# A change to a kernel

A Trainium2 kernel in Tile. Each change is traced through the code before it is run; then its result is given, and at the end why.

## The inputs

From the reference program:

~~~python
D_MODEL = 1024
BATCH = 1
SEQ = 256
DEPTH = 2
HEAD_DIM = 64
Q_BLOCK = 128
NORM_EPS = 1e-6
RWKV_HEADS = 8
RWKV_WIDTH = RWKV_HEADS * HEAD_DIM
RWKV_DECAY_RANK = 64
RWKV_ICLR_RANK = 64
RWKV_GATE_RANK = 128
RWKV_GN_EPS = 64e-5
NSA_Q_HEADS = 8
NSA_KV_GROUPS = 2
NSA_CMP_LEN = 32
NSA_CMP_STRIDE = 16
NSA_CMP_HIDDEN = 256
NSA_SEL_BLOCK = 64
NSA_SEL_TOPN = 16
NSA_WINDOW = 512
NSA_FORCE_SCORE = 1e9
SWA_Q_HEADS = 8
SWA_KV_HEADS = 2
SWA_WINDOW = 128
REL_BUCKETS = 32
REL_MAX_DIST = 128
PEER_HEADS = 8
PEER_NKEYS = 128
PEER_EXPERTS = PEER_NKEYS * PEER_NKEYS
PEER_QDIM = 256
PEER_TOPK = 16
PEER_TOK_BLOCK = 128
RWKV_SPLITS = (RWKV_WIDTH, RWKV_WIDTH, RWKV_WIDTH, RWKV_DECAY_RANK, RWKV_ICLR_RANK, RWKV_GATE_RANK)
NSA_SPLITS = (NSA_Q_HEADS * HEAD_DIM,) + (NSA_KV_GROUPS * HEAD_DIM,) * 6 + (NSA_Q_HEADS * 3,)
SWA_SPLITS = (SWA_Q_HEADS * HEAD_DIM, SWA_KV_HEADS * HEAD_DIM, SWA_KV_HEADS * HEAD_DIM)
GATE_SPLITS = (D_MODEL, D_MODEL, D_MODEL)
~~~

## The kernel

This version passes the check below. Parts that the changes do not touch are left out, as marked.

~~~python
from contextlib import ExitStack
import numpy as np
import concourse.bass as bass
from concourse import mybir
F32 = mybir.dt.float32
F32R = mybir.dt.float32r
BF16 = mybir.dt.bfloat16
F16 = mybir.dt.float16
I32 = mybir.dt.int32
U32 = mybir.dt.uint32
AF = mybir.ActivationFunctionType
OP = mybir.AluOpType
AX = mybir.AxisListType
PSUM = bass.MemoryType.PSUM
P = 128
T = 256
D = 1024
L = 2
H = 8
NB = 128
DECAY = 0.6065306597126334
NEG = -1e30
NOSYNC = mybir.DependencyInfo(mybir.DependencyClass.NoSync, mybir.DependencyReason.DATA)
GS = 32768.0
TC_COLS = 408
CAND = ((0, 1, 16), (1, 1, 8), (2, 2, 5), (4, 4, 3), (8, 8, 1))
NCAND = sum(n * w for _, n, w in CAND)
SPLIT = 48
AHEAD = 100
HOLD = 4
APT = 3
BMP = (1,)
BT = 3
RAW = 3
POOL = (0, 2)
TICK = 7
SWITCH = 16
LAG = 1
ORDER = "rsrrrsrrcsrcrrrnrccrcsrcrrscrncsrrrgnrrrnaagSaSaSSagSgSaggSnggggSagSSnSaagaaaSgSgmSSSamamaSSaagSggSgggggSSmgmmgmmmmmmmmmmmmmmmmmm"
PACE_R, PACE_G = 1.5, 1.8
C_MASK = 0
C_LEV = C_MASK + 3 * P
C_PERM = C_LEV + 32
C_REV = C_PERM + P
C_ONE = C_REV + P
C_CMP = C_ONE + 2
C_SEL = C_CMP + 32
C_BLK = C_SEL + 60
C_ROW = C_BLK + 8
C_END = C_ROW + 48
PV_LN1, PV_LN2, PV_MU, PV_W0, PV_A0, PV_KK, PV_KA, PV_PE, PV_RK = 0, 8, 16, 30, 34, 38, 42, 46, 78
PV_END = 110
def _bucket(n):
    n = np.maximum(n, 0)
    nf = np.maximum(n, 16).astype(np.float32)
    large = 16 + (np.log(nf / np.float32(16)) / np.float32(np.log(8.0)) * np.float32(16)).astype(np.int32)
    return np.where(n < 16, n, np.minimum(large, 31))
def backward(v):
    ap = [list(d) for d in v.ap]
    step, n = ap[-1]
    ap[-1] = [-step, n]
    return bass.AP(tensor=v.tensor, offset=v.offset + step * (n - 1), ap=ap)
def constants():
    f = np.float32
    c = np.zeros((P, C_END), f)
    i = np.arange(P)
    for n in range(3):
        c[:, C_MASK + n * P:C_MASK + (n + 1) * P] = i[:, None] < i[None, :] + (n != 1)
    c[:, C_LEV:C_PERM] = i[:, None] % 64 // 16 == np.arange(32) // 16 * 2 + 1
    c[:, C_PERM:C_PERM + P] = (i[:, None] + 64) % P == i[None, :]
    c[:, C_ONE:C_ONE + 2] = i[:, None] // 64 == np.arange(2)
    t = i[::-1, None, None] + P * np.arange(2)[None, :, None]
    ok = (16 * np.arange(16)[None, None, :] + 31 <= t) & (np.arange(16) < 15)
    c[:, C_CMP:C_CMP + 32] = np.where(ok, 0, NEG).reshape(P, 32)
    c[:, C_SEL:C_BLK] = (i[:, None] // 64 == np.arange(60) // 30) & (i[:, None] % 32 == np.arange(60) % 30)
    c[:, C_REV:C_ONE] = np.eye(P)[::-1]
    c[:, C_BLK:C_ROW] = i[:, None] // 16 == np.arange(8)[None]
    first = np.concatenate([[0], np.cumsum(np.concatenate([[w] * n for _, n, w in CAND]))])[:16]
    c[:, C_ROW:C_ROW + 16] = first
    c[:, C_ROW + 16:C_ROW + 32] = np.diff(first, prepend=0)
    c[:, C_ROW + 32:C_END] = np.arange(16)
    hot = np.zeros((34, 384), f)
    dist = 255 - np.arange(384)
    b = _bucket(dist)
    for m in range(384):
        if dist[m] >= 0:
            hot[b[m], m] = 1
        else:
            hot[32, m] = 1
        if dist[m] >= 128:
            hot[33, m] = 1
    ext = np.zeros((2, 16), f)
    ext[0] = NEG
    ext[1, 8:] = NEG
    return c, hot, ext, np.tile(i.astype(f), (P, 1))
def layout(a):
    def cols(w, idx):
        n = len(idx) // P
        w = w[:, :, idx].reshape(L, 8, P, n, P)
        return w.transpose(0, 3, 2, 1, 4)
    r = np.arange
    o = 1792
    pair = np.concatenate([np.concatenate([r(64 * i, 64 * i + 64), r(256 + 64 * i, 320 + 64 * i)]) for i in range(4)])
    seq = [r(1536, 1664), r(1664, 1792)]
    for i in range(4):
        seq += [r(512 + i * P, 640 + i * P), r(i * P, 128 + i * P), r(1024 + i * P, 1152 + i * P)]
    kc, vc, ks, vs, kw, vw = [o + 512 + n * P + r(P) for n in range(6)]
    seq += [kc, vc, o + pair, ks, kw]
    s = o + 1304
    seq += [s + pair, s + 512 + r(P)]
    g = s + 768
    seq += [g + 1024 + r(D), g + 2048 + r(D), g + r(D)]
    w_in = a["w_in"]
    wa = cols(w_in, np.concatenate(seq))
    tcol = np.concatenate([vs, vw, s + 640 + r(P), o + 1280 + r(24)])
    wt = w_in[:, :, tcol].reshape(L, 4, 2, P, TC_COLS).transpose(0, 1, 3, 2, 4)
    def br(w, rows):
        return w[:, rows].reshape(L, 4, P, 4, 256).transpose(0, 3, 2, 1, 4)
    wbr = np.stack([br(a["w_br_b"], pair), br(a["w_br_c"], pair), br(a["w_br_a"], r(512))], 1)
    pv = np.zeros((L, P, PV_END), np.float32)
    colv = lambda v: v.reshape(L, -1, P).transpose(0, 2, 1)
    mu = a["rwkv_mu"][:, np.concatenate(seq[:14])]
    for at, v in ((PV_LN1, a["ln1_w"]), (PV_LN2, a["ln2_w"]), (PV_MU, mu), (PV_W0, a["rwkv_w0"]),
                  (PV_A0, a["rwkv_a0"]), (PV_KK, a["rwkv_k_k"]), (PV_KA, a["rwkv_k_a"])):
        v = colv(v)
        pv[:, :, at:at + v.shape[2]] = v
    for n, name in enumerate(("nsa_pe_k", "nsa_pe_v")):
        pv[:, :, PV_PE + 16 * n:PV_PE + 16 * n + 16] = a[name].reshape(L, 16, P).transpose(0, 2, 1)
    rk = a["rwkv_r_k"]
    for h in range(H):
        at = PV_RK + (h // 2) * 8 + h
        pv[:, 64 * (h % 2):64 * (h % 2) + 64, at] = rk[:, h]
    w1 = np.stack([a["nsa_ck_w1"], a["nsa_cv_w1"]], 1)
    w1 = w1.reshape(L, 2, 4, 4, P, 256).transpose(0, 1, 2, 4, 3, 5)
    w2 = np.stack([a["nsa_ck_w2"], a["nsa_cv_w2"]], 1).reshape(L, 2, 2, P, 64).transpose(0, 3, 1, 2, 4)
    c, hot, ext, iota = constants()
    d = dict(
        x=a["x"].reshape(2, P, D),
        wa=wa, wt=wt, wbr=wbr,
        wo=a["w_out"].reshape(L, 8, P, D),
        wq=cols(a["peer_wq"], r(2048)),
        ut=a["peer_u"].reshape(L, NB, P, 8, P).transpose(0, 1, 4, 3, 2),
        v=a["peer_v"].reshape(L, NB, P, D),
        subk=a["peer_subkeys"].reshape(L, 16, P, P).transpose(0, 3, 1, 2),
        pv=pv,
        wa2=np.concatenate([a["rwkv_w2"], a["rwkv_a2"]], 1),
        g2=a["rwkv_g2"],
        lnwb=np.stack([a["rwkv_ln_w"], a["rwkv_ln_b"]], 1),
        sink=a["swa_sinks"],
        cw1=w1, cw2=w2,
        lnf=a["lnf_w"].reshape(1, D),
        rel=a["rel_bias"],
        cst=c, eye=np.eye(P, dtype=np.float32), hot=hot, ext=ext, iota=iota,
    )
    return {k: np.ascontiguousarray(v) for k, v in d.items()}
class Pace:
    def __init__(self, gen, rate):
        self.gen, self.rate, self.left = gen, rate, 0.0
    def __call__(self, n):
        if n is None:
# ... lines 161 to 174 left out
class Kernel:
    def __init__(self, ctx, tc, I, out, layers=L):
        self.tc, self.nc, self.I, self.out = tc, tc.nc, I, out
        self.layers = layers
        self.third, self.deep, self.turn, self.hold, self.next = None, False, 0, 0, []
        nc = self.nc
        self.cp = ctx.enter_context(tc.tile_pool(name="cp", bufs=1))
        self.ring = ctx.enter_context(tc.tile_pool(name="ring", bufs=2))
        self.ps = ctx.enter_context(tc.tile_pool(name="ps", bufs=2, space=PSUM))
        self.dram = ctx.enter_context(tc.tile_pool(name="dram", bufs=1, space=bass.MemoryType.DRAM))
        x = self.load_x(I["x"], 2)
        self.ident = self.cp.tile([P, P], F32, name="ident")
        nc.sync.dma_start(self.ident, I["eye"])
        self.pvt = self.cp.tile([P, PV_END], F32, tag="pvt", name="pvt")
        nc.sync.dma_start(self.pvt, I["pv"][0])
        self.neghalf = self.cp.tile([P, 1], F32, name="neghalf")
        nc.gpsimd.memset(self.neghalf, -0.5)
        self.cst = self.cp.tile([P, C_END], F32, name="cst")
        self.ss = self.cp.tile([P, 2, 4], F32, name="ss")
# ... lines 194 to 197 left out
        self.xd = [self.dram.tile([2, P, D], F32, name=f"xd{i}") for i in range(2)]
        for l in range(layers):
            with ExitStack() as ctx:
                self.mixer(l, ctx.enter_context(tc.tile_pool(name=f"mix{l}", bufs=1)))
            self.peer(l)
    def load_x(self, src, parts=1):
        x = []
        n = D // parts
        for t in range(2):
            xt = self.ring.tile([P, D], F32, tag="xt", name="xt")
            for h in range(parts):
                s = slice(h * n, (h + 1) * n)
                self.nc.sync.dma_start(xt[:, s], src[t][:, s])
            x.append(xt)
        return x
    def load(self, src):
        raw = self.ring.tile([P, D], F32, tag="raw", name="raw", bufs=RAW)
        n = 1
        for s in src.shape[1:]:
            n *= s
        v = raw[:, :n]
        if len(src.shape) == 3:
            v = v.rearrange("p (a b) -> p a b", a=src.shape[1])
        self.nc.sync.dma_start(v, src)
        return v
    def load_split(self, src, tiles=None):
        v = self.load(src)
        out = []
        self.turn = (self.turn + 1) % 3
        third = self.turn == 2
        for n, tag in enumerate(("hi", "lo")):
            if tiles or (third and self.third):
                t = (tiles or self.third)[n]
            else:
                t = self.ring.tile([P, D], F32R, tag="xt" if third and self.deep else tag, name=tag)
            n = 1
            for s in v.shape[1:]:
                n *= s
            t = t[:, :n]
            if len(v.shape) == 3:
                t = t.rearrange("p (a b) -> p a b", a=v.shape[1])
            out.append(t)
        with self.tc.high_priority(offset=AHEAD):
            done = self.split(v, *out)
        if self.hold and not tiles:
            self.hold -= 1
            for ins, last in zip(done, self.last):
                self.order(last, ins)
        return out
    def order(self, *seq):
        for a, b in zip(seq, seq[1:]):
            self.tc.add_manual_dep(b.ins, a.ins.name, NOSYNC, reason="issue order")
    def ready(self, srcs, tiles):
        self.next = [self.load_split(s, tiles[2 * n:2 * n + 2]) for n, s in enumerate(srcs)]
    def split(self, src, hi, lo):
        return self.nc.scalar.copy(hi, src), self.nc.vector.tensor_tensor(lo, src, hi.bitcast(F32), op=OP.subtract)
    def mm3(self, p, l, r, first, last):
        mm = self.nc.tensor.matmul
        return [mm(p, lhsT=l[0], rhs=r[0], start=first, stop=False),
                mm(p, lhsT=l[0], rhs=r[1], start=False, stop=False),
                mm(p, lhsT=l[1], rhs=r[0], start=False, stop=last)]
    def pt(self, shape, tag, name=None):
        bufs = {"mm": 2, "sm": 2, "sc": 2, "tp": 1, "po": 1}[tag]
        return self.ps.tile(shape, F32, tag=tag, name=name or tag, bufs=bufs)
    def bias_setup(self):
        nc, I, p = self.nc, self.I, self.mp
        self.bd = self.dram.tile([16, 384], F32, name="bd")
        tab = p.tile([34, 16], F32, name="tab")
        nc.sync.dma_start(tab[0:32], I["rel"])
        nc.sync.dma_start(tab[32:34], I["ext"])
        t2 = lambda: p.tile([P, 2, T], F32, tag="btile", name="btile", bufs=BT).rearrange("p a b -> p (a b)")
        hot = t2()[0:34, 0:384]
# ... lines 270 to 274 left out
        nc.sync.dma_start(self.bd, b)
    def sumsq(self, x, t, h, junk):
        s = slice(h * 512, (h + 1) * 512)
        return self.nc.scalar.activation(junk, x[t][:, s], AF.Square, accum_out=self.ss[:, t, h:h + 1])
    def rstd(self, t):
        nc, r = self.nc, self.ss[:, t, 2:3]
        ins = nc.vector.tensor_scalar(r, self.ss[:, t, 0:1], self.ss[:, t, 1:2], D * 1e-6, op0=OP.add, op1=OP.add)
        nc.gpsimd.tensor_tensor(r, r, self.neghalf, op=OP.pow)
        return r, ins
    def norm_part(self, x, t):
        nc = self.nc
        if t == 0:
            self.nps = [self.pt([P, 2, T], tag) for tag in ("mm", "mm", "sm", "sm")]
        diag = self.cp.tile([P, P], F32, tag="diag", name="diag", bufs=2)
        r, first = self.rstd(t)
        scale = nc.vector.tensor_scalar(diag, self.ident, r, D ** 0.5, op0=OP.mult, op1=OP.mult)
        return first, scale, [
            nc.tensor.matmul(self.nps[k % 4][:, k // 4, t * P:(t + 1) * P], lhsT=x[t][:, k * P:(k + 1) * P], rhs=diag,
                             start=True, stop=True) for k in range(8)]
    def norm_t(self, ln):
        nc, ps = self.nc, self.nps
        zh = self.cp.tile([P, 8, T], F32R, tag="zh", name="zh")
        zl = self.cp.tile([P, 8, T], F32R, tag="zl", name="zl")
# ... lines 298 to 309 left out
        return zh, zl
    def proj(self, src, z, tag="mm"):
        w = self.next.pop(0) if self.next else self.load_split(src)
        p = self.pt([P, T], tag)
        for k in range(8):
            self.mm3(p, (w[0][:, k], w[1][:, k]), (z[0][:, k], z[1][:, k]), k == 0, k == 7)
        return p
    def mixer(self, l, mp):
        nc, I, cst = self.nc, self.I, self.cst
# ... lines 319 to 324 left out
        self.nkeys = mp.tile([P, 16 + 2 * T], F32, name="nkeys")
# ... lines 326 to 333 left out
    def rwkv_in(self, wa):
        nc, I, cst, mp, pv, z, l = self.nc, self.I, self.cst, self.mp, self.pv, self.z, self.l
        act, dve, pe = nc.scalar, nc.vector, nc.tensor
        small = mp.tile([P, 26], F32, name="small")
# ... lines 338 to 342 left out
        wa2 = mp.tile([P, 512], F32, tag="wa2", name="wa2")
        def shifted(c, dst):
            p = self.proj(wa[c], z, "sc" if c < 2 else "mm")
            act.activation(dst, p, AF.Copy, scale=omm[:, c:c + 1])
            dve.scalar_tensor_tensor(dst[:, 1:], p[:, :T - 1], pv[:, PV_MU + c:PV_MU + c + 1], dst[:, 1:],
                                     op0=OP.mult, op1=OP.add)
        zwa = mp.tile([P, T], F32, tag="zwa", name="zwa")
# ... lines 350 to 354 left out
        sg = mp.tile([P, T], F32, name="sg")
# ... lines 356 to 359 left out
        s0sc = mp.tile([P, 4], F32, name="s0sc")
        vt = [mp.tile([P, 512], F32, name=f"vt{t}") for t in range(2)]
        bt = mp.tile([P, 512], F32, tag="bt", name="bt")
        kt = mp.tile([P, 512], F32, name="kt")
        LT = mp.tile([P, 16, P], F32, tag="LT", name="LT")
        TQ = mp.tile([P, 2, 16, P], F32, tag="TQ", name="TQ")
        bk1 = mp.tile([P, 4, 2, P], F32, tag="bk1", name="bk1")
        AR1 = mp.tile([P, 4, 2, P], F32, name="AR1")
        bonus = mp.tile([P, 2, H], F32, name="bonus")
        mask = cst[:, C_MASK:C_MASK + 3 * P].rearrange("p (a t) -> p a t", a=3)
        GMF0 = mp.tile([P, 8, 3, P], F32, tag="GMF", name="GMF")
        def stage_a(i):
            big = mp.tile([P, 12, T], F32, tag="big", name="big", bufs=2)
# ... lines 373 to 405 left out
            nrm = mp.tile([P, 2, 2], F32, tag="nrm", name="nrm", bufs=2)
# ... lines 407 to 454 left out
        def half(t):
            us = slice(8 * t, 8 * t + 8)
            tmp = TQ[:, 1, us].rearrange("p u (b j) -> p u b j", b=8)
            bm = cst[:, C_BLK:C_BLK + 8][:, None, :, None].to_broadcast([P, 8, 8, 16])
            dve.tensor_tensor(tmp, LT[:, us].rearrange("p u (b j) -> p u b j", b=8), bm, op=OP.mult)
            dve.tensor_reduce(dg[:, us], tmp.rearrange("p u b j -> p u j b"), axis=AX.X, op=OP.add)
        dg = mp.tile([P, 16, 16], F32, tag="dg", name="dg")
# ... lines 462 to 473 left out
    def rwkv_scan(self):
        nc, cst, mp = self.nc, self.cst, self.mp
        act, dve, pe = nc.scalar, nc.vector, nc.tensor
        s0sc, vt, bt, kt, LT, TQ, dg, bk1, AR1, bonus, mask, GMF0, sg = self.rw
        d0 = self.dram.tile([16, 8, 16, 16], F32, name="blk0")
        d1 = self.dram.tile([2, 16, 8, 16, 16], F32, name="blk1")
        blk = mp.tile([P, 12, T], F32, tag="big", name="blk", bufs=2).rearrange("p (n a) (b c) -> p n a b c", a=2, c=16)
# ... lines 481 to 502 left out
        GMF1 = mp.tile([P, 8, 3, P], F32, tag="big", name="GMF1", bufs=2)
# ... lines 504 to 513 left out
        def pick(v, odd):
            return blk(v, 32)[..., 16 * odd:16 * odd + 16]
        def blk(v, n=16):
            return v.rearrange("p u (b j) -> p u b j", j=n) if len(v.shape) == 3 else v.rearrange("p (b j) -> p b j", j=n)
        def inv_x(n, g):
            m = 16 << n
            if n:
                p = self.pt([P, 4, m], "sm")
                xx = mp.tile([P, 4, P], F32, tag="inv_x", name="inv_x", bufs=2)
# ... lines 523 to 535 left out
            xx = mp.tile([P, 4, P], F32, tag="inv_x", name="inv_x", bufs=2)
# ... lines 537 to 579 left out
        s0 = mp.tile([P, 4, P], F32, name="s0")
        big = mp.tile([P, 12, T], F32, tag="big", name="big", bufs=2)
        part = lambda n: big[:, 2 * n:2 * n + 2].rearrange("p a (b c d) -> p (a b) c d", b=2, c=2)
# ... lines 583 to 608 left out
        g2 = mp.tile([P, 512], F32, tag="bt", name="g2")
        nc.sync.dma_start(g2, self.I["g2"][self.l])
        lnwb = mp.tile([P, 2, 512], F32, tag="sq", name="lnwb")
        src = self.I["lnwb"][self.l]
        nc.sync.dma_start(lnwb, bass.AP(tensor=src.tensor, offset=src.offset, ap=[[0, P], [512, 2], [1, 512]]))
# ... lines 614 to 628 left out
        oab = mp.tile([P, 2, 4, T], F32R, tag="GMF", name="oa")
# ... lines 630 to 641 left out
        for t in range(2):
            ysq, y = part(t).rearrange("p a b c -> p (a b) c"), part(4 + t)
            st = mp.tile([P, 2, H], F32, tag="st", name="st", bufs=2)
# ... lines 645 to 663 left out
    def heads_proj(self, wa, c0, name):
        q = self.mp.tile([P, 4, T], F32, tag=name, name=name)
        setattr(self, name, q)
        for i in range(4):
            p = self.proj(wa[c0 + i], self.z)
            for t in range(2):
                self.nc.scalar.activation(q[:, i, t * P:(t + 1) * P], backward(p[:, t * P:(t + 1) * P]), AF.Copy,
                                          scale=0.125)
            yield
    def tcols(self):
# ... lines 674 to 682 left out
        self.vc = vc = mp.tile([P, 2, 384], F32, name="vc")
        gt = mp.tile([P, 2, H, 3], F32, name="gt")
# ... lines 685 to 689 left out
        self.gt = mp.tile([P, 2, H, 3], F32, name="gr")
        nc.vector.tensor_scalar(self.gt, p, 0.5, 0.5, op0=OP.mult, op1=OP.add)
    def compress(self, wa):
        nc, mp, cst, I, l = self.nc, self.mp, self.cst, self.I, self.l
        act, dve, pe = nc.scalar, nc.vector, nc.tensor
        kcv = mp.tile([P, 4, T], F32, tag="apt", name="kcv", bufs=APT)[:, 0:2]
# ... lines 696 to 700 left out
        rh = mp.tile([P, 4, T], F32, tag="o_h", name="rh", bufs=2).rearrange("p a b -> p (a b)")
# ... lines 702 to 713 left out
        w2 = mp.tile([P, 2, 2, 64], F32, name="cw2")
# ... lines 715 to 725 left out
        flat = mp.tile([P, 2, T], F32, tag="btile", name="flat", bufs=BT)[:, 0]
# ... lines 727 to 731 left out
        hid = mp.tile([P, 2, 2, 30], F32, tag="hid", name="hid")
# ... lines 733 to 740 left out
        self.vcmp = vcmp = mp.tile([48, 2, 64], F32, name="vcmp")
        nc.gpsimd.memset(vcmp, 0.0)
        self.pcs = [mp.tile([48, 2, P], F32, name=f"pc{n}") for n in range(2)]
# ... lines 744 to 753 left out
    def bias_tile(self, h0):
        b = self.mp.tile([P, 2, T], F32, tag="btile", name="btile", bufs=BT)
        src = self.bd[h0:h0 + 2, 0:T]
        self.nc.sync.dma_start(b, bass.AP(tensor=src.tensor, offset=src.offset, ap=[[1, P], [384, 2], [1, T]]))
        return b
    def attend(self, t, g, hp, q, keys, nbr, btile, cmp=False, gates=None, sink=None):
        nc, mp, cst = self.nc, self.mp, self.cst
        act, dve, pe = nc.scalar, nc.vector, nc.tensor
        n = P * (t + 1)
        lo = 64 * g
        pr = [mp.tile([P, nbr, T], F32, tag="as", name="as", bufs=4) for _ in range(2)]
        pT = mp.tile([P, 2, 4, P], F32, tag="apt", name="apt", bufs=APT)
        st = mp.tile([P, 4, 6], F32, tag="ast", name="ast", bufs=3)
        mx, sm = st[:, 0], st[:, 1]
        qs = lambda j: q[lo:lo + 64, 2 * hp + j, t * P:(t + 1) * P]
        if cmp:
            apc = mp.tile([P, 64], F32, tag="apc", name="apc", bufs=2)
# ... lines 771 to 842 left out
    def heads(self, name, q, keys, nbr, hbase, values, cmp=False, gates=None, sink=None):
        o = [self.mp.tile([P, 4, T], F32R, tag="o_" + n, name="o", bufs=2) for n in ("h", "l")]
        setattr(self, name, o)
        for hp in range(2):
# ... lines 847 to 866 left out
    def swa_in(self, wa):
# ... lines 868 to 870 left out
        self.sink = mp.tile([P, H], F32, name="sink")
        src = self.I["sink"][self.l]
        self.nc.sync.dma_start(self.sink, bass.AP(tensor=src.tensor, offset=src.offset, ap=[[0, P], [1, H]]))
        self.sk = mp.tile([P, 1, T], F32, name="sk")
# ... lines 875 to 879 left out
    def nsa_in(self, wa):
        nk = self.nkeys[:, 16:].rearrange("p (b t) -> p b t", b=2)
        for i in range(2):
            self.nc.scalar.copy(nk[:, i], self.proj(wa[20 + i], self.z))
            yield
        yield from self.heads_proj(wa, 16, "nq")
    def attends(self):
        vc = self.vc
        yield from self.heads("oc", self.sq, self.sk, 1, 8, lambda k, b, g: vc[:, k, 256 + 64 * g:320 + 64 * g],
                              sink=self.sink)
        yield from self.heads("ob", self.nq, self.nkeys[:, 16:].rearrange("p (b t) -> p b t", b=2), 2, 0,
                              lambda k, b, g: vc[:, k, b * P + 64 * g:b * P + 64 * g + 64], True, self.gt)
    def gates(self, wa):
        mp = self.mp
        self.m = [self.ring.tile([P, 4, T], F32, tag="xt", name="mg") for _ in range(2)]
        m = [v[:, k] for v in self.m for k in range(4)]
        self.g = {1: m}
        for n, shapes in ((1, None), (0, (("wa2", 2), ("bk1", 4), ("zwa", 1), ("dg", 1))), (2, (("LT", 8),))):
            if shapes is not None:
                tiles = [mp.tile([P, c, T], F32, tag=tag, name="gate") for tag, c in shapes]
                self.g[n] = [v[:, k] for v in tiles for k in range(v.shape[1])]
            for d in range(8):
                self.nc.scalar.activation(self.g[n][d], self.proj(wa[27 + 8 * n + d], self.z), AF.Tanh, scale=0.5)
                yield
    def merges(self):
        for n, name in ((1, "oc"), (0, "ob"), (2, "oa")):
            yield from self.merge(n, getattr(self, name))
# ... lines 907 to 920 left out
    def mix_out(self):
        nc, I, l = self.nc, self.I, self.l
        act, dve, m = nc.scalar, nc.vector, self.m
        mh = self.cp.tile([P, 8, T], F32R, tag="zh", name="mh")
        ml = self.cp.tile([P, 8, T], F32R, tag="zl", name="ml")
# ... lines 926 to 929 left out
        tiles = self.mp.tile([P, 4, D], F32R, tag="TQ", name="ready")
        self.ready([I["wq"][l, j] for j in range(2)], [tiles[:, j] for j in range(4)])
        tiles = self.mp.tile([P, 2, D], F32R, tag="big", name="third", bufs=2)
        self.third = [tiles[:, 0], tiles[:, 1]]
        xr = self.load_x(I["x"] if l == 0 else self.xd[1])
        self.xr = self.accum(lambda k: I["wo"][l, k], 8, (mh, ml), lambda: xr)
        for t in range(2):
            nc.sync.dma_start(self.xd[0][t], self.xr[t])
    def accum(self, src, n, z, xr, norm=True):
        acc = [self.pt([P, 512], tag) for tag in ("sc", "sc", "tp", "po")]
        dve = self.nc.vector
        def part(k, t, h, a, w):
            return self.mm3(acc[2 * t + h], [v[:, t * P:(t + 1) * P] for v in a], [v[:, h * 512:(h + 1) * 512] for v in w],
                     k == 0, k == n - 1)
        tail = []
        for k in range(n):
            if k == SWITCH and self.deep:
                tiles = self.cp.tile([P, 2, D], F32R, tag="zh", name="third")
                self.third, self.deep = [tiles[:, 0], tiles[:, 1]], False
            if k == n - 4:
                xr = xr()
            w = self.load_split(src(k))
            a = z(k) if callable(z) else [v[:, k] for v in z]
            if k >= n - 2:
                tail.append((k, a, w))
                continue
            for t in range(2):
                for h in range(2):
                    part(k, t, h, a, w)
        mms, adds, sqs, norms = [], [], [], []
        for t in range(2):
            for h in range(2):
                for k, a, w in tail:
                    mms += part(k, t, h, a, w)
                s = slice(h * 512, (h + 1) * 512)
                adds.append(dve.tensor_tensor(xr[t][:, s], xr[t][:, s], acc[2 * t + h], op=OP.add))
                sqs.append(self.sumsq(xr, t, h, acc[2 * t + h]))
            if norm:
                norms.append(self.norm_part(xr, t))
        if norm:
            (r0, d0, t0), (r1, d1, t1) = norms
            self.order(*mms, *t0, *t1)
            self.order(adds[0], adds[1], r0, adds[2], d0, adds[3], r1, d1)
        else:
            self.order(*mms)
            self.order(*adds)
        self.order(*sqs)
        self.third = None
        return xr
    def peer(self, l):
        nc, I = self.nc, self.I
        act, dve, pe = nc.scalar, nc.vector, nc.tensor
        with ExitStack() as ctx:
            hp = ctx.enter_context(self.tc.tile_pool(name=f"peer{l}", bufs=1))
            HA = hp.tile([P, SPLIT, T], F32, name="HA")
            sl = hp.tile([P, T // 4, 2, 4], F16, name="sl")
            gp = hp.tile([P, T // 4, 2, 4], F16, name="gp")
            with self.tc.tile_pool(name=f"route{l}", bufs=1) as rp:
                self.z = self.norm_t(self.pvt[:, PV_LN2:PV_LN2 + 8])
                if l + 1 < self.layers:
                    self.pvt = self.cp.tile([P, PV_END], F32, tag="pvt", name="pvt")
                    nc.sync.dma_start(self.pvt, I["pv"][l + 1])
                sub = rp.tile([P, 16, P], F32, name="sub")
                nc.sync.dma_start(sub, I["subk"][l])
                qT = rp.tile([P, 16, T], F32, name="qTp")
# ... lines 995 to 1001 left out
                for b in range(SPLIT):
                    self.expert_h(l, b, HA[:, b], None)
                    run(1)
                run(None)
            hp = ctx.enter_context(self.tc.tile_pool(name=f"late{l}", bufs=1))
            HB = hp.tile([P, NB - SPLIT, T], F32, name="HB")
            blk = lambda b: HA[:, b] if b < SPLIT else HB[:, b - SPLIT]
            self.hdone, self.tok = 0, 0
            run = Pace(self.gate_map(hp, (sl, gp), HA, HB), PACE_G)
            for b in range(SPLIT, NB):
                self.expert_h(l, b, blk(b), hp, self.tok)
                self.hdone += 1
                run(1)
            run(None)
            def a_of(b):
                ah = hp.tile([P, T], F32R, tag="ah", name="ah", bufs=2)
                al = hp.tile([P, T], F32R, tag="al", name="al", bufs=2)
                self.split(blk(b), ah, al)
                return ah, al
            if l + 1 < self.layers:
                tiles = [hp.tile([P, D], F32R, tag="oh", name="ready", bufs=2) for _ in range(2)]
                self.ready([I["wa"][l + 1, 0]], tiles)
            if l + 1 == self.layers:
                lnf = hp.tile([P, D], F32, tag="oh", name="lnf", bufs=2)
                src = I["lnf"]
                nc.sync.dma_start(lnf, bass.AP(tensor=src.tensor, offset=src.offset, ap=[[0, P], [1, D]]))
                act.mul(lnf, lnf, D ** 0.5)
            self.xnew = self.accum(lambda b: I["v"][l, b], NB, a_of, lambda: self.load_x(self.xd[0]),
                                     l + 1 < self.layers)
            for t in range(2):
                if l + 1 < self.layers:
                    nc.sync.dma_start(self.xd[1][t], self.xnew[t])
            if l + 1 == self.layers:
                self.final(self.xnew, lnf)
    def expert_h(self, l, b, dst, pool, tok=0):
        p = self.proj(self.I["ut"][l, b], self.z)
        if tok < T:
            self.nc.scalar.activation(dst[:, tok:], p[:, tok:], AF.Gelu)
        if tok:
            tmp = pool.tile([P, T], F32, tag="gel", name="gel", bufs=2)
            self.nc.scalar.activation(tmp[:, :tok], p[:, :tok], AF.Gelu)
            self.nc.vector.tensor_tensor(dst[:, :tok], dst[:, :tok], tmp[:, :tok], op=OP.mult)
    def route(self, rp, sub, qT, slots):
        nc, cst = self.nc, self.cst
        act, dve, pe = nc.scalar, nc.vector, nc.tensor
        top = [rp.tile([P, 16, 16], F32, name=f"top{t}") for t in range(2)]
        idx = [rp.tile([P, 16, 16], U32, name=f"idx{t}") for t in range(2)]
        for c in range(4):
            while self.qdone < 4 * c + 4:
                yield None
            for t in range(2):
                S = rp.tile([P, 4, P], F32, tag="S", name="S", bufs=3)
# ... lines 1054 to 1061 left out
        k16 = rp.tile([P, 2, 16, 16], BF16, name="k16")
        for n, at in enumerate((C_ROW, C_ROW + 32)):
            nc.gpsimd.tensor_copy(k16[:, n], cst[:, at:at + 16, None].to_broadcast([P, 16, 16]))
        row = cst[:, C_ROW:C_ROW + 32].rearrange("p (n a) -> p n a", n=2)
        for t in range(2):
            ix = rp.tile([P, 16, 16], F32, name="ix")
# ... lines 1068 to 1070 left out
            cand = rp.tile([P, H, NCAND], F32, name="cand")
# ... lines 1072 to 1078 left out
            sc = rp.tile([P, H, 16], F32, name="scr")
            ps_ = rp.tile([P, H, 16], U32, name="pos")
# ... lines 1081 to 1083 left out
            dl = rp.tile([P, H, 16], F32, name="dl")
# ... lines 1085 to 1087 left out
            pf = rp.tile([P, H, 16], F32, name="posf")
            pb = rp.tile([P, H, 16], BF16, name="posb")
# ... lines 1090 to 1093 left out
            e = rp.tile([P, H, 16], F32, name="e")
            i1 = rp.tile([P, H, 16], F32, name="i1")
            for n in range(2):
                eq = rp.tile(full, BF16, tag="eq", name="eq")
                w = rp.tile(full, F32, tag="w", name="w")
# ... lines 1099 to 1108 left out
                if n == 0:
                    ei = rp.tile([P, H, 16], I32, name="ei")
                    ej = rp.tile([P, H, 16], I32, name="ej")
# ... lines 1112 to 1115 left out
                    e0 = rp.tile([P, H, 16], F32, name="e0")
                    act.copy(e0, ej)
                    pb = rp.tile([P, H, 16], BF16, name="posb2")
                    dve.tensor_tensor(pb, pf, e0, op=OP.subtract)
                    e = rp.tile([P, H, 16], F32, name="e2")
                    yield 0.8
            gt = rp.tile([P, H, 16], F32, name="gt")
            dve.tensor_tensor(gt, sc, sc[:, :, 0:1].to_broadcast([P, H, 16]), op=OP.subtract)
            act.activation(gt, gt, AF.Exp)
            sm = rp.tile([P, H], F32, name="gsum")
            dve.tensor_reduce(sm, gt, axis=AX.X, op=OP.add)
            dve.reciprocal(sm, sm)
            dve.tensor_tensor(gt, gt, sm[:, :, None].to_broadcast([P, H, 16]), op=OP.mult)
# ... lines 1129 to 1139 left out
    def top16(self, v, val, idx):
        dve = self.nc.vector
        dve.max(val[:, 0:8], v)
        dve.max_index(idx[:, 0:8], val[:, 0:8], v)
        dve.match_replace(out=v, in_to_replace=val[:, 0:8], in_values=v, imm_value=-3e38)
        dve.max(val[:, 8:16], v)
        dve.max_index(idx[:, 8:16], val[:, 8:16], v)
    def gate_map(self, hp, slots, HA, HB):
        nc = self.nc
        act, dve, pe = nc.scalar, nc.vector, nc.tensor
        sl, gp = slots
        iota2 = hp.tile([P, P, 2], F16, name="iota2")
        oh = hp.tile([P, 4, P, 4], F16, tag="oh", name="iota", bufs=2)
        iota = oh.bitcast(F32).rearrange("p a b c -> p (a b c)")[:, :P]
        nc.sync.dma_start(iota, self.I["iota"])
        nc.gpsimd.tensor_copy(iota2, iota[:, :, None].to_broadcast([P, P, 2]))
        for t0 in range(0, T, 4):
            ts = slice(t0, t0 + 4)
            full = [P, 4, P, 2]
            ohg = hp.tile([P, 4, 2, P, 2], F16, tag="oh", name="oh", bufs=2)
            oh, og = ohg[:, 0:2], ohg[:, 2:4]
            two = lambda v: v[:, t0 // 4].rearrange("p n (a j) -> p (n a) j", j=2)[:, :, None].to_broadcast(full)
            dve.tensor_tensor(oh.rearrange("p n a i j -> p (n a) i j"), iota2[:, None].to_broadcast(full), two(sl),
                              op=OP.is_equal)
            for n in range(2):
                dve.tensor_tensor(og[:, n], oh[:, 0], two(gp)[:, 2 * n:2 * n + 2], op=OP.mult)
            p = self.pt([P, 4, P], "sc")
            for j in range(4):
                for n in range(2):
                    pe.matmul(p[:, j], lhsT=oh[:, 1, j // 2, :, j % 2], rhs=og[:, n, j // 2, :, j % 2], start=n == 0,
                              stop=n == 1)
            pv = p.rearrange("p t i -> p i t")
            dve.scalar_tensor_tensor(HA[:, :, ts], HA[:, :, ts], 1 / GS, pv[:, :SPLIT], op0=OP.mult, op1=OP.mult)
            hb = HB[:, :, ts]
            n = self.hdone
            if n:
                dve.scalar_tensor_tensor(hb[:, :n], hb[:, :n], 1 / GS, pv[:, SPLIT:SPLIT + n], op0=OP.mult, op1=OP.mult)
            if n < NB - SPLIT:
                act.activation(hb[:, n:], pv[:, SPLIT + n:], AF.Copy, scale=1 / GS)
            self.tok = t0 + 4
            yield 1.8
    def final(self, x, lnf):
        nc = self.nc
        for t in range(2):
            r, _ = self.rstd(t)
            for h in range(2):
                s = slice(h * 512, (h + 1) * 512)
                nc.vector.scalar_tensor_tensor(x[t][:, s], x[t][:, s], r, lnf[:, s], op0=OP.mult, op1=OP.mult)
                (nc.sync if h else nc.scalar).dma_start(self.out[t][:, s], x[t][:, s])
def run_arrays(arrays, layers=L):
    import concourse.bacc as bacc
    import concourse.tile as tile
    from concourse.bass_utils import run_bass_kernel_spmd
    nc = bacc.Bacc("TRN2", target_bir_lowering=False, num_devices=1)
    I = {k: nc.dram_tensor(k, v.shape, mybir.dt.from_np(v.dtype), kind="ExternalInput").ap() for k, v in arrays.items()}
    out = nc.dram_tensor("out", (2, P, D), F32, kind="ExternalOutput").ap()
    with tile.TileContext(nc, schedule_with_timeline_sim=True) as tc:
        with ExitStack() as ctx:
            Kernel(ctx, tc, I, out, layers)
    return run_bass_kernel_spmd(nc, [arrays], core_ids=[0]).results[0]["out"]
def kernel(**inputs):
    arrays = layout({k: np.asarray(v) for k, v in inputs.items()})
    return run_arrays(arrays).reshape(1, T, D)
~~~

## The check

Each version is built for the chip and then run in the instruction-level simulator with its race detector on. The run must end, and the outputs must be finite and agree with the reference within bounds. A version can fail by a data race, a semaphore race, a deadlock, NaN or inf, wrong values, a read of memory that it has not written, or a refusal by the build. The simulator fills memory that was never written with NaN and refuses most reads of bytes that still belong to an earlier tile. Tile gives a tile its slot at its first write; tiles of one tag take their slots in the order in which the code first writes them, while other ready work may be reordered; a deadlock over slots is found when the kernel is built.

## Change 1, to the kernel above

~~~diff
--- before.py
+++ after.py
@@ -36,6 +36,11 @@
 TICK = 7
 SWITCH = 16
 LAG = 1
+ND = 12
+NC = NB - ND
+FROM1, TO0, TO1 = 19, 80, 106
+IF_AT = 40
+CHUNK = 8
 ORDER = "rsrrrsrrcsrcrrrnrccrcsrcrrscrncsrrrgnrrrnaagSaSaSSagSgSaggSnggggSagSSnSaagaaaSgSgmSSSamamaSSaagSggSgggggSSmgmmgmmmmmmmmmmmmmmmmmm"
 PACE_R, PACE_G = 1.5, 1.8
 C_MASK = 0
@@ -93,6 +98,19 @@
     ext[0] = NEG
     ext[1, 8:] = NEG
     return c, hot, ext, np.tile(i.astype(f), (P, 1))
+def quads():
+    i = np.arange(P)
+    same = i[:, None] % 32 == i[None, :] % 32
+    m = i // 32
+    q = np.zeros((P, 7, P), np.float32)
+    q[:, 0] = same & (m[:, None] < m[None, :])
+    q[:, 1] = same & (m[:, None] > m[None, :])
+    for n in range(4):
+        q[:, 2 + n] = same & (m[:, None] == n)
+    q[:, 6, :NC] = NC * 512 + m[:, None] * P + np.arange(NC)
+    q[:, 6, NC] = -65536.0 * m
+    q[:, 6, NC + 1] = 1.0
+    return q
 def layout(a):
     def cols(w, idx):
         n = len(idx) // P
@@ -134,13 +152,15 @@
     w1 = w1.reshape(L, 2, 4, 4, P, 256).transpose(0, 1, 2, 4, 3, 5)
     w2 = np.stack([a["nsa_ck_w2"], a["nsa_cv_w2"]], 1).reshape(L, 2, 2, P, 64).transpose(0, 3, 1, 2, 4)
     c, hot, ext, iota = constants()
+    turn = (r(P)[None, :] - r(NB)[:, None]) % P
+    skew = lambda w: w.reshape(L, NB, P, D)[:, r(NB)[:, None], turn]
     d = dict(
         x=a["x"].reshape(2, P, D),
         wa=wa, wt=wt, wbr=wbr,
         wo=a["w_out"].reshape(L, 8, P, D),
         wq=cols(a["peer_wq"], r(2048)),
-        ut=a["peer_u"].reshape(L, NB, P, 8, P).transpose(0, 1, 4, 3, 2),
-        v=a["peer_v"].reshape(L, NB, P, D),
+        ut=skew(a["peer_u"]).reshape(L, NB, P, 8, P).transpose(0, 1, 4, 3, 2),
+        v=skew(a["peer_v"]).reshape(L * NB * P, D),
         subk=a["peer_subkeys"].reshape(L, 16, P, P).transpose(0, 3, 1, 2),
         pv=pv,
         wa2=np.concatenate([a["rwkv_w2"], a["rwkv_a2"]], 1),
@@ -150,7 +170,8 @@
         cw1=w1, cw2=w2,
         lnf=a["lnf_w"].reshape(1, D),
         rel=a["rel_bias"],
-        cst=c, eye=np.eye(P, dtype=np.float32), hot=hot, ext=ext, iota=iota,
+        cst=c, eye=np.eye(P, dtype=np.float32), hot=hot, ext=ext, iota=iota, quad=quads(),
+        low=np.tile((r(P) % 32).astype(np.int32)[:, None], (1, NC)),
     )
     return {k: np.ascontiguousarray(v) for k, v in d.items()}
 class Pace:
@@ -220,6 +241,9 @@
             v = v.rearrange("p (a b) -> p a b", a=src.shape[1])
         self.nc.sync.dma_start(v, src)
         return v
+    def gather(self, src, row, dst):
+        self.nc.gpsimd.indirect_dma_start(out=dst, out_offset=None, in_=src,
+                                          in_offset=bass.IndirectOffsetOnAxis(ap=row, axis=0))
     def load_split(self, src, tiles=None):
         v = self.load(src)
         out = []
@@ -1006,18 +1030,32 @@
             hp = ctx.enter_context(self.tc.tile_pool(name=f"late{l}", bufs=1))
             HB = hp.tile([P, NB - SPLIT, T], F32, name="HB")
             blk = lambda b: HA[:, b] if b < SPLIT else HB[:, b - SPLIT]
-            self.hdone, self.tok = 0, 0
+            dA = self.dram.tile([NC * P, T], F32, name=f"act{l}")
+            self.l, self.hdone, self.tok = l, 0, 0
+            kept = [0, 0]
+            def keep():
+                for h in range(2):
+                    if self.tok < P * (h + 1):
+                        continue
+                    ready = min(SPLIT + self.hdone, NC)
+                    while kept[h] < ready:
+                        b = kept[h]
+                        n = min(CHUNK, (SPLIT if b < SPLIT else NC) - b)
+                        if b + n > ready:
+                            break
+                        src = HA[:, b:b + n] if b < SPLIT else HB[:, b - SPLIT:b - SPLIT + n]
+                        nc.sync.dma_start(dA[b * P:(b + n) * P, h * P:(h + 1) * P].rearrange("(b p) t -> p b t", p=P),
+                                          src[:, :, h * P:(h + 1) * P])
+                        kept[h] += n
             run = Pace(self.gate_map(hp, (sl, gp), HA, HB), PACE_G)
             for b in range(SPLIT, NB):
                 self.expert_h(l, b, blk(b), hp, self.tok)
                 self.hdone += 1
                 run(1)
+                keep()
             run(None)
-            def a_of(b):
-                ah = hp.tile([P, T], F32R, tag="ah", name="ah", bufs=2)
-                al = hp.tile([P, T], F32R, tag="al", name="al", bufs=2)
-                self.split(blk(b), ah, al)
-                return ah, al
+            keep()
+            assert kept == [NC, NC]
             if l + 1 < self.layers:
                 tiles = [hp.tile([P, D], F32R, tag="oh", name="ready", bufs=2) for _ in range(2)]
                 self.ready([I["wa"][l + 1, 0]], tiles)
@@ -1026,13 +1064,94 @@
                 src = I["lnf"]
                 nc.sync.dma_start(lnf, bass.AP(tensor=src.tensor, offset=src.offset, ap=[[0, P], [1, D]]))
                 act.mul(lnf, lnf, D ** 0.5)
-            self.xnew = self.accum(lambda b: I["v"][l, b], NB, a_of, lambda: self.load_x(self.xd[0]),
-                                     l + 1 < self.layers)
+            self.xnew = self.experts_out(l, hp, HA, blk, dA, l + 1 < self.layers)
             for t in range(2):
                 if l + 1 < self.layers:
                     nc.sync.dma_start(self.xd[1][t], self.xnew[t])
             if l + 1 == self.layers:
                 self.final(self.xnew, lnf)
+    def experts_out(self, l, hp, HA, blk, dA, norm):
+        nc, I = self.nc, self.I
+        dve = nc.vector
+        acc = [self.pt([P, 512], tag) for tag in ("sc", "sc", "tp", "po")]
+        room = HA.rearrange("p b t -> p (b t)")
+        room_r = HA.bitcast(F32R).rearrange("p b t -> p (b t)")
+        count = [0, 0]
+        def acts(src):
+            ah = hp.tile([P, T], F32R, tag="ah", name="ah", bufs=2)
+            al = hp.tile([P, T], F32R, tag="al", name="al", bufs=2)
+            self.split(src, ah, al)
+            return ah, al
+        def ready(b, ts, dense=False):
+            if dense:
+                return ts, acts(blk(b)), self.load_split(I["v"][(l * NB + b) * P:(l * NB + b + 1) * P])
+            n, count[0] = count[0], count[0] + 1
+            cut = lambda v, at, w: v[:, at * w:(at + 1) * w]
+            raw, ag = cut(room, n % 5, D), cut(room, 44 + n % 4, T)
+            self.gather(I["v"], self.vrows.bitcast(U32)[:, b:b + 1], raw)
+            self.gather(dA, self.rows.bitcast(U32)[:, b:b + 1], ag)
+            w = cut(room_r, 5 + n % 3, D), cut(room_r, 8 + n % 3, D)
+            self.split(raw, *w)
+            return ts, acts(ag), w
+        begun = set()
+        def part(item, t, h, last=False):
+            _, a, w = item
+            first = (t, h) not in begun
+            begun.add((t, h))
+            return self.mm3(acc[2 * t + h], [v[:, t * P:(t + 1) * P] for v in a], [v[:, h * 512:(h + 1) * 512] for v in w],
+                            first, last)
+        def both(item):
+            for t in item[0]:
+                for h in range(2):
+                    part(item, t, h)
+        two, one = [(j, (0, 1)) for j in range(FROM1, TO0)], []
+        left, right = list(range(FROM1)), list(range(TO0, TO1))
+        while left or right:
+            if len(left) * (TO1 - TO0) >= len(right) * FROM1:
+                one.append((left.pop(0), (0,)))
+            else:
+                one.append((right.pop(0), (1,)))
+        tail, two = two[-2:], two[:-2]
+        seq, n1, n2 = [], len(one), len(two)
+        while one or two:
+            seq.append((one if len(one) * n2 > len(two) * n1 else two or one).pop(0))
+        for b in range(NC, NB):
+            both(ready(b, (0, 1), True))
+        self.deep = False
+        ahead = []
+        for n, (b, ts) in enumerate(seq):
+            if n == IF_AT:
+                ahead = [ready(*seq[n + k]) for k in range(2)]
+                flag = nc.values_load(self.flag, min_val=0, max_val=1 << 20)
+                with self.tc.If(flag > 0):
+                    for j in range(FROM1):
+                        both(ready(j, (1,)))
+                    for j in range(TO0, TO1):
+                        both(ready(j, (0,)))
+                    for j in range(TO1, NC):
+                        both(ready(j, (0, 1)))
+            both(ahead.pop(0) if ahead else ready(b, ts))
+        xr = self.load_x(self.xd[0])
+        items = [ready(*v) for v in tail]
+        mms, adds, sqs, norms = [], [], [], []
+        for t in range(2):
+            for h in range(2):
+                for n, item in enumerate(items):
+                    mms += part(item, t, h, n == 1)
+                s = slice(h * 512, (h + 1) * 512)
+                adds.append(dve.tensor_tensor(xr[t][:, s], xr[t][:, s], acc[2 * t + h], op=OP.add))
+                sqs.append(self.sumsq(xr, t, h, acc[2 * t + h]))
+            if norm:
+                norms.append(self.norm_part(xr, t))
+        if norm:
+            (r0, d0, t0), (r1, d1, t1) = norms
+            self.order(*mms, *t0, *t1)
+            self.order(adds[0], adds[1], r0, adds[2], d0, adds[3], r1, d1)
+        else:
+            self.order(*mms)
+            self.order(*adds)
+        self.order(*sqs)
+        return xr
     def expert_h(self, l, b, dst, pool, tok=0):
         p = self.proj(self.I["ut"][l, b], self.z)
         if tok < T:
@@ -1119,6 +1238,10 @@
                     dve.tensor_tensor(pb, pf, e0, op=OP.subtract)
                     e = rp.tile([P, H, 16], F32, name="e2")
                     yield 0.8
+            dve.tensor_tensor(e, e, i1, op=OP.add)
+            wrap = rp.tile([P, H, 16], F32, name="wrap")
+            dve.tensor_scalar(wrap, e, float(P), float(P), op0=OP.is_ge, op1=OP.mult)
+            dve.tensor_tensor(e, e, wrap, op=OP.subtract)
             gt = rp.tile([P, H, 16], F32, name="gt")
             dve.tensor_tensor(gt, sc, sc[:, :, 0:1].to_broadcast([P, H, 16]), op=OP.subtract)
             act.activation(gt, gt, AF.Exp)
@@ -1153,6 +1276,7 @@
         iota = oh.bitcast(F32).rearrange("p a b c -> p (a b c)")[:, :P]
         nc.sync.dma_start(iota, self.I["iota"])
         nc.gpsimd.tensor_copy(iota2, iota[:, :, None].to_broadcast([P, P, 2]))
+        cnt = self.pt([P, 2, P], "tp")
         for t0 in range(0, T, 4):
             ts = slice(t0, t0 + 4)
             full = [P, 4, P, 2]
@@ -1161,13 +1285,17 @@
             two = lambda v: v[:, t0 // 4].rearrange("p n (a j) -> p (n a) j", j=2)[:, :, None].to_broadcast(full)
             dve.tensor_tensor(oh.rearrange("p n a i j -> p (n a) i j"), iota2[:, None].to_broadcast(full), two(sl),
                               op=OP.is_equal)
+            g = gp[:, t0 // 4].rearrange("p n (a j) -> p n a j", j=2)
             for n in range(2):
-                dve.tensor_tensor(og[:, n], oh[:, 0], two(gp)[:, 2 * n:2 * n + 2], op=OP.mult)
+                dve.tensor_tensor(og[:, n], oh[:, 0], g[:, n, :, None].to_broadcast([P, 2, P, 2]), op=OP.mult)
             p = self.pt([P, 4, P], "sc")
             for j in range(4):
                 for n in range(2):
                     pe.matmul(p[:, j], lhsT=oh[:, 1, j // 2, :, j % 2], rhs=og[:, n, j // 2, :, j % 2], start=n == 0,
                               stop=n == 1)
+                at = t0 + j
+                pe.matmul(cnt[:, at // P], lhsT=oh[:, 1, j // 2, :, j % 2], rhs=oh[:, 0, j // 2, :, j % 2],
+                          start=at % P == 0, stop=at % P == P - 1)
             pv = p.rearrange("p t i -> p i t")
             dve.scalar_tensor_tensor(HA[:, :, ts], HA[:, :, ts], 1 / GS, pv[:, :SPLIT], op0=OP.mult, op1=OP.mult)
             hb = HB[:, :, ts]
@@ -1178,6 +1306,84 @@
                 act.activation(hb[:, n:], pv[:, SPLIT + n:], AF.Copy, scale=1 / GS)
             self.tok = t0 + 4
             yield 1.8
+        yield from self.lists(hp, cnt)
+    def lists(self, hp, cnt):
+        nc = self.nc
+        act, dve, pe = nc.scalar, nc.vector, nc.tensor
+        quad = hp.tile([P, 7, P], F32, name="quad")
+        nc.sync.dma_start(quad, self.I["quad"])
+        low = hp.tile([P, NC], I32, name="low")
+        nc.sync.dma_start(low, self.I["low"])
+        four = lambda n: hp.tile([P, 2, 4, P], F32, tag="oh", name=n, bufs=2)
+        ms, cf = four("ms"), four("cf")
+        s = ms[:, 1].rearrange("p a b -> p (a b)")[:, :4 * NC].rearrange("p (a b) -> p a b", a=4)
+        cand = cf[:, 0].rearrange("p a b -> p (a b)")[:, :4 * NC]
+        f = cf[:, 1, 0:2, :NC]
+        m4 = ms[:, 0].rearrange("p a b -> p (a b)")[:, :4 * NC]
+        m = m4.rearrange("p (a b) -> p a b", a=4)
+        dve.tensor_scalar(f, cnt[:, :, :NC], 0.5, None, op0=OP.is_ge)
+        dve.tensor_tensor(m[:, 1], f[:, 0], f[:, 1], op=OP.mult)
+        dve.tensor_tensor(m[:, 0], f[:, 0], m[:, 1], op=OP.subtract)
+        dve.tensor_tensor(m[:, 2], f[:, 1], m[:, 1], op=OP.subtract)
+        dve.tensor_tensor(m[:, 3], f[:, 0], m[:, 2], op=OP.add)
+        dve.tensor_scalar(m[:, 3], m[:, 3], -1.0, 1.0, op0=OP.mult, op1=OP.add)
+        yield 1.0
+        ends = hp.tile([P, 8], F32, name="ends")
+        nc.gpsimd.memset(ends[:, 0:1], 0.0)
+        sf = s.rearrange("p a b -> p (a b)")
+        dve.tensor_tensor_scan(sf, m4, m4, initial=0.0, op0=OP.add, op1=OP.max)
+        dve.tensor_copy(ends[:, 1:5], s[:, :, NC - 1])
+        o = self.pt([P, 8], "sc")
+        pe.matmul(o[:, 0:4], lhsT=quad[:, 0], rhs=ends[:, 1:5], start=True, stop=False)
+        pe.matmul(o[:, 0:4], lhsT=quad[:, 1], rhs=ends[:, 0:4], start=False, stop=True)
+        for n in range(4):
+            pe.matmul(o[:, 4:8], lhsT=quad[:, 2 + n], rhs=ends[:, 1:5], start=n == 0, stop=n == 3)
+        off = hp.tile([P, 8], F32, name="off")
+        act.copy(off, o)
+        dve.tensor_tensor(s, s, off[:, 0:4, None].to_broadcast([P, 4, NC]), op=OP.add)
+        dve.tensor_tensor(sf, sf, m4, op=OP.mult)
+        rank = cf[:, 1, 2, :NC]
+        dve.tensor_reduce(rank, s.rearrange("p a b -> p b a"), axis=AX.X, op=OP.add)
+        yield 1.0
+        ri, own = ms.bitcast(I32)[:, 1, 0, :NC], ms.bitcast(I32)[:, 1, 1, :NC]
+        dve.tensor_scalar(ri, rank, -1.0, None, op0=OP.add)
+        dve.tensor_scalar(own, ri, 3, 16, op0=OP.bitwise_and, op1=OP.logical_shift_left)
+        dve.tensor_scalar(ri, ri, 2, 9, op0=OP.logical_shift_right, op1=OP.logical_shift_left)
+        dve.tensor_tensor(rank, own, ri, op=OP.subtract)
+        dve.tensor_tensor(rank, rank, quad[:, 6, :NC], op=OP.add)
+        p = self.pt([P, 4 * NC], "sc")
+        for n in range(4):
+            pe.matmul(p[:, n * NC:(n + 1) * NC], lhsT=quad[:, 2 + n], rhs=rank, start=True, stop=True)
+        act.activation(cand, p, AF.Identity, bias=quad[:, 6, NC:NC + 1])
+        dve.scalar_tensor_tensor(cand, cand, 65536.0, cand, op0=OP.is_lt, op1=OP.mult)
+        over = hp.tile([P, 4], F32, name="over")
+        dve.tensor_scalar(over[:, 0:1], off[:, 4:5], 4.0 * FROM1, None, op0=OP.is_lt)
+        dve.tensor_scalar(over[:, 1:2], off[:, 5:6], 4.0 * TO0, None, op0=OP.is_gt)
+        dve.tensor_scalar(over[:, 2:3], off[:, 6:7], 4.0 * TO1, None, op0=OP.is_gt)
+        o = self.pt([1, 3], "sc")
+        pe.matmul(o, lhsT=quad[:, 6, NC + 1:NC + 2], rhs=over[:, 0:3], start=True, stop=True)
+        flag = hp.tile([1, 2], F32, name="flag")
+        dve.tensor_reduce(flag[:, 0:1], o, axis=AX.X, op=OP.add)
+        self.flag = hp.tile([1, 1], I32, name="flagi")
+        dve.tensor_copy(self.flag, flag[:, 0:1])
+        yield 1.0
+        top = ms[:, 0, 0]
+        n = -(-NC // 8)
+        for j in range(n):
+            t8 = top[:, 8 * j:8 * j + 8]
+            dve.max(t8, cand)
+            if j < n - 1:
+                dve.match_replace(out=cand, in_to_replace=t8, in_values=cand, imm_value=-3e38)
+            yield 0.6
+        dve.tensor_copy(ri, top[:, :NC])
+        dve.tensor_scalar(own, ri, P - 1, 7, op0=OP.bitwise_and, op1=OP.logical_shift_left)
+        dve.tensor_scalar(ri, ri, 3 * P, 2, op0=OP.bitwise_and, op1=OP.logical_shift_right)
+        dve.tensor_tensor(own, own, ri, op=OP.bitwise_or)
+        self.rows = hp.tile([P, NC], I32, name="rows")
+        self.vrows = hp.tile([P, NC], I32, name="vrows")
+        dve.tensor_tensor(self.rows, own, low, op=OP.bitwise_or)
+        dve.tensor_single_scalar(self.vrows, self.rows, self.l * NB * P, op=OP.bitwise_or)
+        yield 1.0
     def final(self, x, lnf):
         nc = self.nc
         for t in range(2):
~~~

### Trace

1. The hunks, in order.
- Constants: ND=12, NC=116, FROM1/TO0/TO1=19/80/106, IF_AT=40, CHUNK=8.
- `quads()`, `skew`, new inputs `quad` and `low`; `v` is flattened to [L·NB·P, D].
- `gather`: an indirect DMA on GpSimd.
- `peer`: DRAM tile `dA`; `keep()` stores HA/HB blocks; `accum` is replaced by `experts_out`.
- `experts_out`: acc tags sc, sc, tp, po; HA reused as `room` (F32) and `room_r` (F32R); tags ah/al; a `tc.If`.
- `route`: `e = (e + i1) mod 128`.
- `gate_map`: PSUM `cnt` on tag tp; new `g` view; count matmuls.
- `lists`: tiles quad, low, ms/cf (tag oh), ends, off, over, flag, rows, vrows; three sc PSUM tiles.

2. `keep()`. For b<48, n=min(8,48−b) gives six chunks. For b≥48 the starts are 48, 56, …, 104, then 112 with n=4, ending at 116, so `kept == [NC, NC]` holds after the last call, where tok=256 and hdone=80. A chunk is stored only when `tok ≥ 128(h+1)` and the block lies below SPLIT+hdone, so both the gate product and the Gelu are already traced. All 116·128 rows of `dA`, both halves, are written before the first gather is traced.

3. `cnt` and its written-bits. `cnt` is [P,2,128] fp32, 1 KiB in one bank. Group 0 runs at=0..127 with start at 0 and stop at 127. Group 1 starts at at=128. Does the second start spoil group 0? The Trainium skill, PSUM — Partial Sum Buffer, states that a first matmul clears the bits of the bank and leaves the data, and that matmuls start and complete in program order. Group 0 is finished by then and never accumulated again. The `p` groups sit in sc tiles, which are other banks. Tag tp has one slot: `cnt` is last read by the `is_ge` in `lists`, and acc[2] is first written later. No slot cycle arises.

4. `lists`, space and shapes. ms/cf are 2·4·128·4 = 4096 bytes, the size of `ohg` (4·2·128·2·2). After them come two "ready" tiles or `lnf` on tag oh, whose first writes follow in code order, and ms/cf are last read inside `lists`. `late` holds HB at 81920 bytes; growth is quad 3584, low/rows/vrows 464 each, and a few 32-byte tiles, about 5.1 KiB. The total cannot be formed, since `mixer` and parts of `route` are left out. `p` is 464 fp32 and `o` is 8, each inside a bank. `o[:, 4:8]` starts after `o[:, 0:4]` has stopped. `top` receives 15·8=120 columns and 116 are read. `top` aliases `m4`, whose last read, `sf*m4`, comes earlier.

5. Rank arithmetic. The classes are only-t0, both, only-t1, neither. The scan gives a running count, because max with m4 changes nothing on a non-negative sum. For class c in quadrant q, the offset is the sum of end_c over lower quadrants plus end_{c−1} over higher ones. Added to the own running count, this gives a 1-based rank over the 464 entries of a residue mod 32. The key is (r&3)·65536 − (r>>2)·512 + 59392 + 128m + b. The largest low part is 59392+384+115 = 59891 < 65536. The smallest is 59392 − 115·512 = 512 > 0. After the bias −65536·m, other owners are negative or zeroed, so the top 116 are the partition's own, by ascending slot. Row = b·128 + 32m + low, at most 14847, inside `dA`. `vrows` ORs in l·16384 without overlap. The int operands `own − ri` stay below 2^24.

6. Coverage. Slots 0..18 run t0 only, which needs every class-1 or class-2 entry at rank ≥76. `over0` fires when end0 < 76, and `over1`, `over2` guard slots 80 and 106 the same way. The If adds exactly the skipped (slot, half) pairs. seq has 45+59=104 items, so n=40 is reached. The 12 dense blocks come first and start all four acc groups; the tail stops them. Where route's `e` and `i1` go is left out (lines 1129 to 1139).

7. The `room` ring, n%5 raw, n%4 ag, n%3 weights. raw covers columns 0..5119, w 5120..11263, ag 11264..12287, which is 48·256 exactly. Before the If, count=40. `ahead` takes n=40 and 41, weight slots 40%3=1 and 41%3=2. Inside the If the first `ready` has n=42, slot 0; the second has n=43, slot 1, the third slot 2. Do they overwrite the weights of `ahead`, consumed after the If? They do, when the branch is taken. The ah/al tiles matter as well: `ahead` holds two ah and two al tiles, with bufs=2, whose readers `both(ahead.pop(0))` lie after the If. The body of the If allocates a third ah at `acts(ag)`. Both slots are held until matmuls that come after the block, and the block is scheduled as a unit. The third tile's first write needs a slot that frees only after the block ends. That is a cycle over slots, whatever the flag's value, and it is found at build.

8. Is anything refused before that? Tracing of all instructions precedes scheduling, so operand checks come first. `gather(I["v"], …, raw)` is F32 to F32 on GpSimd with a U32 [P,1] index; `dA` is F32 as well. `dve.tensor_tensor(rank, own, ri)` reads I32 and writes F32, a conversion by the fp32 ALU. The bitwise pairs are I32 to I32, with both ops bitwise. `tensor_reduce` reads one PSUM input `o`. `room_r` is an F32R view of the F32 tile HA, written by `split` under that view before the matmul reads it. Whether a matmul may read an F32R view of a tile declared F32 that DMAs also write: the Trainium skill does not say. The one-column `lhsT` with N=3 in fp32 is unusual, but no printed line forbids it.

9. Can step 7 be escaped? `both(ahead.pop(0) if ahead else …)` at n=40 is outside the `with`, after it in code. The last dense or sparse item before n=40 has been consumed, so the two live tiles are exactly those of `ahead`. The first If item, `ready(0,(1,))`, calls `acts`, with `bufs=2` on both lines. No line gives the If body other tags or a third slot. acc needs no new slot inside the block, so ah/al are the only cycle.

10. Weighing. The slot cycle on ah/al across the If follows from printed lines on every schedule and is met at build. A refusal over space or the F32R view would come earlier or alongside, but neither follows from a printed line. The weight overwrite of step 7 gives wrong values only if the build passes and the flag is set, so it ranks last. The forecast is a deadlock found at build: the third ah tile in the If waits on readers placed after the If.

Verdict before the run: it deadlocks (chance of passing: 7 in 100).

### Result

The version deadlocked.

~~~text
DeadlockException: Deadlock detected!
Tile raw_14708 (needed by I-14709, InstDMACopy from kernel.py::242) is waiting for a slot of tag 'raw' (without tag= or offset=, a tile's tag is its name) of pool 'ring' (bufs=3); all of that tag's slots are held by raw_14595, raw_14627, raw_14675.
Tile ah_12055 (needed by I-12046, BassTileConditionalBlock from kernel.py::1126) is waiting for a slot of tag 'ah' (without tag= or offset=, a tile's tag is its name) of pool 'late0' (bufs=2); all of that tag's slots are held by ah_12016, ah_12028.
If the tiles on a line above must be live at the same time, raise bufs= for their tag or give some of them another tag.
  line 1408, in kernel: return run_arrays(arrays).reshape(1, T, D)
  line 1402, in run_arrays: with tile.TileContext(nc, schedule_with_timeline_sim=True) as tc:
~~~

## Trying a fix

Step 7 already found this: `ah_12055`, needed by the block `I-12046`, is the third `ah`, and `ah_12016` and `ah_12028` are the two of `ahead`. The `raw_14708` line names a later load and is likely a consequence. Dropping `ahead` also ends the weight overwrite that step 7 names.

~~~diff
--- before.py
+++ after.py
@@ -1119,8 +1119,6 @@
             both(ready(b, (0, 1), True))
         self.deep = False
-        ahead = []
         for n, (b, ts) in enumerate(seq):
             if n == IF_AT:
-                ahead = [ready(*seq[n + k]) for k in range(2)]
                 flag = nc.values_load(self.flag, min_val=0, max_val=1 << 20)
                 with self.tc.If(flag > 0):
@@ -1131,5 +1129,5 @@
                     for j in range(TO1, NC):
                         both(ready(j, (0, 1)))
-            both(ahead.pop(0) if ahead else ready(b, ts))
+            both(ready(b, ts))
         xr = self.load_x(self.xd[0])
         items = [ready(*v) for v in tail]
~~~

Every `ah` and `al` traced before the block now has its last reader before it, so both slots free for the block, and no room weights stay live across it. All 104 items still run once, and the If still adds the skipped pairs. The remaining risks are the reuse of two slots by 55 items inside the block, and a fault the deadlock hid, such as values resting on left-out lines of `route`. A pass is more likely than not. Chance of passing: 66 in 100.

The patched version was refused by the build.

~~~text
DOES NOT COMPILE: [INTERNAL_ERROR] [NCC_INLA001] Unhandled exception with message: === BIR verification failed ===
Reason: Instruction output is consumed by FP32r matmult I-11162 but is not rounded to FP32r
Instruction: I-4890
Opcode: Activation
Instruction Source: (Activation: I-4890)Source Kernel "run_arrays:"File "kernel.py",line 1156
Output index: 0
Argument AP:
Access Pattern: [[12288,128],[1,256]]
Offset: 0
Memory Location: {HA_4191}@SB<0,75104>(128x49152)#Internal DebugInfo: <HA_4191||[128, 48, 256]>
[cut]
~~~

### A second try, on top of the first

The slot deadlock is gone; the build now refuses a fault it hid. The message, cut at its end, names `I-4890`, an Activation at line 1156 writing 256 elements at offset 0 of `HA_4191`: a Gelu in `expert_h`, block 0, as F32. The FP32r matmult `I-11162` consumes that memory location. The weight ring holds columns 5120 to 11263 of `HA`, so these bytes are no weights; the check likely goes by location. The line `room_r = HA.bitcast(F32R)` set it off, step 8's open point. A repair can give the weights a location that only `split` writes. A new F32R tile of tag `HA` takes the same slot once `HA` is dead. The gathers also write unrounded, so `raw` and `ag` go to `HB`: columns up to 12287 are stored blocks below the dense ones, which start at 17408.

~~~diff
--- before.py
+++ after.py
@@ -1006,5 +1006,6 @@
         with ExitStack() as ctx:
             hp = ctx.enter_context(self.tc.tile_pool(name=f"peer{l}", bufs=1))
-            HA = hp.tile([P, SPLIT, T], F32, name="HA")
+            base = hp
+            HA = base.tile([P, SPLIT, T], F32, tag="HA", name="HA")
             sl = hp.tile([P, T // 4, 2, 4], F16, name="sl")
             gp = hp.tile([P, T // 4, 2, 4], F16, name="gp")
@@ -1065,5 +1066,5 @@
                 nc.sync.dma_start(lnf, bass.AP(tensor=src.tensor, offset=src.offset, ap=[[0, P], [1, D]]))
                 act.mul(lnf, lnf, D ** 0.5)
-            self.xnew = self.experts_out(l, hp, HA, blk, dA, l + 1 < self.layers)
+            self.xnew = self.experts_out(l, hp, base, HB, blk, dA, l + 1 < self.layers)
             for t in range(2):
                 if l + 1 < self.layers:
@@ -1071,10 +1072,10 @@
             if l + 1 == self.layers:
                 self.final(self.xnew, lnf)
-    def experts_out(self, l, hp, HA, blk, dA, norm):
+    def experts_out(self, l, hp, base, HB, blk, dA, norm):
         nc, I = self.nc, self.I
         dve = nc.vector
         acc = [self.pt([P, 512], tag) for tag in ("sc", "sc", "tp", "po")]
-        room = HA.rearrange("p b t -> p (b t)")
-        room_r = HA.bitcast(F32R).rearrange("p b t -> p (b t)")
+        room = HB.rearrange("p b t -> p (b t)")
+        room_r = base.tile([P, SPLIT * T], F32R, tag="HA", name="room")
         count = [0, 0]
         def acts(src):
~~~

Every writer of the new tile is a `split` output in F32R, as with the `xt` tiles that share a slot between F32 and F32R. It is 49152 bytes a partition, the size of `HA`, so no space is added. All uses of `HA` are traced before its first write, so no slot cycle arises. The gathers overwrite `HB` blocks only after the stores of `keep`. The doubt left is a further refusal, a race round the If, or values resting on left-out lines of `route`. Chance of passing: 70 in 100.

The patched version passed the check.

The patched version passed, so the build accepts both mends; it was not run on a chip. The patch cures the slot cycle and the refusal over rounding, and keeps the gathers, the lists and the `tc.If`. It gives up the two items prepared ahead of the block. The second mend answers the verifier's rule and mends no wrong value that a run has shown: before and after it, the weights that the matmuls read from the ring are written by `split` alone. The run does not show whether the branch was taken, nor does it test the weight overwrite alone.

## Why change 1 failed

Slots: the conditional block is one unit to the scheduler, so a slot it needs must be released by work placed before it. The rule comes from the message, which names the block itself as the one that waits. The earlier kernel's `a_of` used the same tags and `bufs=2`, but its `tail` held two items with no third allocation before their matmuls.

Rounding: by the verifier's message, an output that an FP32r matmult consumes must be rounded to FP32r. The weights in the ring's own columns are written by `split` alone, yet the write it names lies outside them. That, with the pass once the weights had their own tile, bears out a test by memory location: one tile cannot hold plain F32 results and F32R operands under two views. Before the change, `hi`, `lo`, `ah` and `al` were separate tiles declared F32R, and `HA` reached the matmuls only through `split`.

On a chip. The build stops while the instructions are being ordered, so no program exists and nothing reaches a chip.

The trace in hindsight. Step 7 decided it, and step 9 closed the escape. The slot refusal's `raw` line was likely a stall behind the block, since it went with the cycle, so step 9's "only cycle" stands.

Step 8 left the F32R view of `HA` open, and the first try's run shows that it is refused. Steps 8 and 10 have the order wrong for it: "operand checks come first" and "earlier or alongside" do not hold for this check, which showed only once the cycle was gone. The patched version keeps `lists` and `gather`, which settles for the build and simulator the doubts on the one-column `lhsT` and on space for the new tiles. The weight overwrite of step 7 was not run. Step 4's space total and step 6's use of `e` and `i1` rested on left-out lines.

To carry over. When tiles are prepared before a `tc.If` and read by work that must come after it, count for each tag the slots held across the block against `bufs`: if all are held, a block that needs a slot of that tag cannot start. Check hand-indexed views such as `n % 3` for the same overlap, since they overwrite instead of waiting. When a dead F32 tile's space is reused for F32R matmul operands, take a new F32R tile of the same tag rather than a view of the old one.
